# A change to a kernel

A Trainium2 kernel in Tile. Each change is traced through the code before it is run; then its result is given, and at the end why.

## The inputs

From the reference program:

~~~python
D_MODEL = 1024
BATCH = 1
SEQ = 2048
DEPTH = 1
PLE_DIM = 256
MLA_HEADS = 4
QK_NOPE_DIM = 128
QK_ROPE_DIM = 64
QK_HEAD_DIM = QK_NOPE_DIM + QK_ROPE_DIM
V_HEAD_DIM = 128
Q_LORA_RANK = 256
KV_LORA_RANK = 128
ROPE_THETA = 10000.0
MLA_WIDTH = MLA_HEADS * V_HEAD_DIM
Q_BLOCK = 128
MLSTM_HEADS = 4
MLSTM_HEAD_DIM = 128
MLSTM_WIDTH = MLSTM_HEADS * MLSTM_HEAD_DIM
CONV_WIDTH = 4
CHUNK = 64
D_MIX = MLA_WIDTH + MLSTM_WIDTH
IN_SIZES = (Q_LORA_RANK, KV_LORA_RANK, QK_ROPE_DIM, MLSTM_WIDTH, MLSTM_WIDTH, MLSTM_WIDTH, MLSTM_WIDTH, MLSTM_HEADS, MLSTM_HEADS)
D_IN = sum(IN_SIZES)
D_FF = ((8 * D_MODEL + 3 * 256 - 1) // (3 * 256)) * 256
EPS = 1e-6
kernel_name = "hymba_mla_mlstm_layer"
_drawn_inputs = setup_inputs
def setup_inputs(seed: int = 0) -> dict:
    key = jax.random.key(seed)
    ks = jax.random.split(key, 26)
    f32 = jnp.float32
    def nrm(k, shape, scale):
        return jax.random.normal(k, shape, f32) * scale
    def gain(k, shape):
        return 1.0 + 0.05 * jax.random.normal(k, shape, f32)
    L = DEPTH
    x = nrm(ks[0], (BATCH, SEQ, D_MODEL), 1.0)
    p = nrm(ks[1], (DEPTH, BATCH, SEQ, PLE_DIM), 1.0)
    offset = jax.random.randint(ks[2], (BATCH, 1), 0, 1024, dtype=jnp.int32)
    positions = (offset + jnp.arange(SEQ, dtype=jnp.int32)[None, :]).astype(jnp.int32)
    return {
        "x": x,
        "p": p,
        "positions": positions,
        "attn_pre_norm": gain(ks[3], (L, D_MODEL)),
        "attn_post_norm": gain(ks[4], (L, D_MODEL)),
        "w_in": nrm(ks[5], (L, D_MODEL, D_IN), D_MODEL ** -0.5),
        "q_norm": gain(ks[6], (L, Q_LORA_RANK)),
        "kv_norm": gain(ks[7], (L, KV_LORA_RANK)),
        "w_uq": nrm(ks[8], (L, Q_LORA_RANK, MLA_HEADS * QK_HEAD_DIM), Q_LORA_RANK ** -0.5),
        "w_ukv": nrm(ks[9], (L, KV_LORA_RANK, MLA_HEADS * (QK_NOPE_DIM + V_HEAD_DIM)), KV_LORA_RANK ** -0.5),
        "conv_w": nrm(ks[10], (L, CONV_WIDTH, 2 * MLSTM_WIDTH), CONV_WIDTH ** -0.5),
        "conv_b": nrm(ks[11], (L, 2 * MLSTM_WIDTH), 0.02),
        "gate_bias_i": nrm(ks[12], (L, MLSTM_HEADS), 0.1),
        "gate_bias_f": 3.0 + nrm(ks[13], (L, MLSTM_HEADS), 0.5),
        "mlstm_norm": gain(ks[14], (L, MLSTM_WIDTH)),
        "w_out": nrm(ks[15], (L, D_MIX, D_MODEL), D_MIX ** -0.5),
        "ffn_pre_norm": gain(ks[16], (L, D_MODEL)),
        "ffn_post_norm": gain(ks[17], (L, D_MODEL)),
        "w_gate": nrm(ks[18], (L, D_MODEL, D_FF), D_MODEL ** -0.5),
        "w_up": nrm(ks[19], (L, D_MODEL, D_FF), D_MODEL ** -0.5),
        "w_down": nrm(ks[20], (L, D_FF, D_MODEL), D_FF ** -0.5),
        "w_ple_proj": nrm(ks[21], (L, PLE_DIM, D_MODEL), PLE_DIM ** -0.5),
        "w_ple_gate": nrm(ks[22], (L, D_MODEL, D_MODEL), D_MODEL ** -0.5),
    }
def setup_inputs(seed=0):
    import zlib
    import numpy as np
    out = dict(_drawn_inputs(seed))
    spreads = {}
    factors = {'q_norm': 7.204,
     'kv_norm': 4.168,
     'conv_b': 28.607,
     'gate_bias_i': 200.0,
     'gate_bias_f': 30.832,
     'mlstm_norm': 8.0}
    for name, (base, spread) in spreads.items():
        noise = np.random.default_rng([zlib.crc32(name.encode()), seed]).standard_normal(out[name].shape)
        drawn = base * np.exp(spread * noise) if base else spread * noise
        out[name] = __import__('jax').numpy.asarray(drawn.astype(out[name].dtype))
    for name, factor in factors.items():
        out[name] = (out[name] * factor).astype(out[name].dtype)
    return out
~~~

## The kernel

This version passes the check below. Parts that the changes do not touch are left out, as marked.

~~~python
import functools
import math
from contextlib import ExitStack
import concourse.bass as bass
import concourse.tile as tile
from concourse import mybir
F32 = mybir.dt.float32
F32R = mybir.dt.float32r
I32 = mybir.dt.int32
AF = mybir.ActivationFunctionType
ALU = mybir.AluOpType
AX = mybir.AxisListType
# ... lines 13 to 15 left out
D = 1024
T = 2048
TB = 512
NB = T // TB
KD = D // P
# ... lines 21 to 34 left out
SHARED = dict(acc=6, tt=2, sq=1, ld=5, wr=4, st=2, xh=28, xl=28, wh=7, wl=7)
OWN = dict(raw=4, ct=7, ppl=5, ao=2, mq=2)
# ... lines 37 to 40 left out
def two_pi_parts():
# ... lines 42 to 45 left out
    for _ in range(6):
        e = math.floor(math.log2(float(rest)))
        step = Fraction(2) ** (e - 10)
        part = (rest // step) * step
        parts.append(float(part))
        rest -= part
    return parts
class Layer:
# ... lines 54 to 59 stand in the diff
    def tl(self, name, dt=F32):
        pool = self.shared if name in SHARED else self.g
        return pool.tile([P, TB + 3 if name == "raw" else TB], dt, name=name, bufs=SHARED.get(name) or OWN[name])
    def setup(self):
        nc, a = self.nc, self.a
        c = self.const = self.pool(self.ctx, "const")
        self.ones = c.tile([P, 1], F32, name="ones")
# ... lines 67 to 70 left out
        self.shared = self.pool(self.ctx, "tiles")
# ... lines 72 to 97 left out
        self.q_r = [dt([2, P, TB], F32, name=f"q_r{b}") for b in range(NB)]
        self.k_r = [dt([64, TB], F32, name=f"k_r{b}") for b in range(NB)]
        self.mix = [dt([2 * H, P, TB], F32, name=f"mix{b}") for b in range(NB)]
        self.y1 = [dt([KD, P, TB], F32, name=f"y1_{b}") for b in range(NB)]
        self.h1 = [dt([KD, P, TB], F32, name=f"h1_{b}") for b in range(NB)]
        self.h1op = [dt([7, P, TB], F32, name=f"h1op{k}") for k in range(4)]
        self.hfop = [[dt([7, P, TB], F32, name=f"hfop{i}_{m}") for m in range(KF // 2)] for i in range(2)]
# ... lines 105 to 111 stand in the diff
    def split(self, src, hi, lo, hi_eng="act", lo_eng="dve"):
        if hi_eng == "act":
            self.nc.scalar.copy(out=hi, in_=src)
        else:
            self.nc.vector.tensor_copy(out=hi, in_=src)
        self.tt(lo_eng, lo, src, hi.bitcast(F32), ALU.subtract)
    def mm3(self, out, w, x, start, stop, onto=False):
# ... lines 119 to 122 left out
    def rsqrt(self, pool, name, m, shape, v=None):
# ... lines 124 to 127 left out
        for _ in range(3):
# ... lines 129 to 137 left out
    def rms_begin(self, pool, acc, n, name="nrm"):
        nc = self.nc
        st = self.aux()
        for j in range(4):
            nc.tensor.matmul(st[:, j:j + 1], acc[:, j * P:(j + 1) * P], self.rmean[n], start=True, stop=True)
# ... lines 143 to 145 left out
    def along(self, ps, y):
        for j in range(4):
            self.nc.tensor.transpose(ps[:, j * P:(j + 1) * P], y[:, j:j + 1].broadcast_to([P, P]), self.ident)
    def rms_end(self, y, tag="acc"):
# ... lines 150 to 152 left out
        self.nc.scalar.copy(out=r, in_=rb)
        return r
    def defer(self, f, hooks=1):
        self.later.append([hooks, f])
    def rms_later(self, acc, n, then, hooks=1, lag=0):
        def begin():
            y = self.rms_begin(self.g, acc, n)
            f = lambda: then(self.rms_end(y))
            for _ in range(lag):
                f = lambda f=f: self.soon.append(f)
            self.soon.append(f)
        if hooks == int(hooks):
            self.defer(begin, hooks)
        else:
            self.defer(lambda: self.soon.append(begin), int(hooks))
    def run_later(self):
        due = []
        for x in self.later:
            x[0] -= 1
            if x[0] <= 0:
                due.append(x)
        self.later = [x for x in self.later if x[0] > 0]
        for _, f in due:
            f()
    def run_soon(self):
        todo, self.soon = self.soon, []
        for f in todo:
            f()
    def last(self, engine):
        engine = getattr(mybir.EngineType, engine)
        return next(i for i in reversed(self.nc.cur_bb.bb.instructions) if i.engine == engine)
    def after(self, engine):
        return self.tc.issue_after(self.last(engine))
    def behind(self):
        return self.after("PE")
    @staticmethod
    def spaced(steps, n):
        return [f for x in steps for f in [x] + (n - 1) * [lambda: None]]
    def tick(self):
# ... lines 192 to 197 stand in the diff
        self.marks = self.marks[-SLACK - 1:]
        mark = self.marks[0] if self.marks else None
        return ExitStack() if mark is None else self.tc.issue_after(mark)
    def bank(self):
        return self.ps.tile([P, TB], F32, name="ps")
    def aux(self):
        return self.psx.tile([P, TB], F32, name="psx")
    def square_sum(self, acc, src, first, eng="dve", tag="sq"):
        nc = self.nc
        if first:
            nc.scalar.activation(out=acc, in_=src, func=AF.Square)
            return
        sq = self.tl(tag)
        nc.scalar.activation(out=sq, in_=src, func=AF.Square)
        self.tt(eng, acc, acc, sq, ALU.add)
    def acc_tile(self):
        return self.tl("acc")
    def load(self, src, alt=False, tag=None, n=TB):
        t = self.tl(tag or ("ct" if alt else "ld"))
        self.nc.sync.dma_start(out=t[:, :n], in_=src)
        return t
    def x_pair(self, src, lo_eng="dve"):
        hi = self.tl("xh", F32R)
        lo = self.tl("xl", F32R)
        self.split(src, hi, lo, "act", lo_eng)
        return hi, lo
    def w_pair(self, src, n=TB, lo_eng="dve"):
        hi = self.tl("wh", F32R)
        lo = self.tl("wl", F32R)
        self.split(src[:, :n], hi[:, :n], lo[:, :n], "act", lo_eng)
        return hi, lo
    def w_load(self, src, n=TB):
        t = self.tl("wr")
        self.nc.sync.dma_start(out=t[:, :n], in_=src)
        return t
    def lead_first(self, get):
        st = self.xs = {}
        self.raws = {}
        self.ops = [[] for _ in range(7)]
        for n, k in enumerate(LEAD):
            x = self.raws[k] = get(k, 0, "ct" if n > 5 else "xl" if n % 2 else "xh")
            st[k, 0] = self.x_pair(x, "dve")
            self.ops[0 if k < 4 else 2].append(st[k, 0])
    def lead_second(self, get):
        ops, raws, st, tt = self.ops, self.raws, self.xs, self.tt
        late = {}
        def straight(kk):
            for k in (kk, 4 + kk):
                x = late[k] = get(k, 1, None)
                st[k, 1] = self.x_pair(x, "dve")
            ops[6].append(st[4 + kk, 1])
        def sums(kk):
            b11, b12, b21, b22 = raws[kk], late[kk], raws[4 + kk], late[4 + kk]
# ... lines 251 to 253 left out
            ops[1].append(self.x_pair(t2, "dve"))
            tt("dve", b12, b22, b12, ALU.subtract)
            ops[3].append(self.x_pair(b12, "dve"))
            ops[4].append(self.x_pair(t1))
            tt("dve", b21, b21, t2, ALU.subtract)
            ops[5].append(self.x_pair(b21))
        for n, (f, kk) in enumerate(((straight, 0), (straight, 1), (sums, 0), (straight, 2), (sums, 1), (straight, 3),
                                     (sums, 2), (sums, 3))):
# ... lines 262 to 266 left out
        return ops
    def w_ops(self, w1, w2, first):
        tt = self.tt
        a11, a12 = self.w_load(w1[:, 0:512]), self.w_load(w1[:, 512:1024])
        a21, a22 = self.w_load(w2[:, 0:512]), self.w_load(w2[:, 512:1024])
# ... lines 272 to 275 left out
        o0 = self.w_pair(a11)
        o2 = self.w_pair(a12)
        tt("dve", s2, s1, a11, ALU.subtract)
        def sixth():
            tt("dve", a12, a12, s2, ALU.subtract)
            return self.w_pair(a12)
        if first:
            o6 = sixth()
        o1 = self.w_pair(s2)
        o4 = self.w_pair(s1)
        tt("dve", a21, a11, a21, ALU.subtract)
        o3 = self.w_pair(a21)
        o5 = self.w_pair(a22)
        if not first:
            o6 = sixth()
        return [o0, o1, o2, o3, o4, o5, o6]
    def w_sum(self, w1, w2, n, dst):
        tt = self.tt
        a11, a12, a21, a22 = (self.load(w[:, z * n:(z + 1) * n], n=n)[:, :n] for w in (w1, w2) for z in range(2))
        s1, s2 = (self.tl("tt")[:, :n] for _ in range(2))
        tt("dve", s1, a21, a22, ALU.add)
        tt("dve", s2, s1, a11, ALU.subtract)
        tt("dve", a21, a11, a21, ALU.subtract)
        s4 = self.tl("sq")[:, :n]
        tt("dve", s4, a12, s2, ALU.subtract)
        for i, x in enumerate((a11, s2, a12, a21, s1, a22, s4)):
            self.nc.sync.dma_start(out=dst[i][:, :n], in_=x)
    def fed(self, hi, lo, src, n=TB):
        hi, lo = self.tl(hi, F32R), self.tl(lo, F32R)
        raw = lo.bitcast(F32)[:, :n]
        self.nc.sync.dma_start(out=raw, in_=src)
        self.nc.scalar.copy(out=hi[:, :n], in_=raw)
        self.tt("dve", lo[:, :n], raw, hi[:, :n].bitcast(F32), ALU.subtract)
        return hi, lo
    def w_fed(self, src, n):
        o = {i: self.fed("wh", "wl", src[i][:, :n], n) for i in FED}
        return [o[i] for i in range(7)]
    def x_sums(self, b11, b12, b21, b22, dst, t3, t4):
        tt, dma = self.tt, self.nc.sync.dma_start
# ... lines 315 to 319 left out
        dma(out=dst[4], in_=t1)
        tt("dve", t2, b22, t1, ALU.subtract)
        dma(out=dst[1], in_=t2)
        tt("dve", t3, b22, b12, ALU.subtract)
        dma(out=dst[3], in_=t3)
        tt("dve", t4, b21, t2, ALU.subtract)
        dma(out=dst[5], in_=t4)
# ... lines 327 to 337 stand in the diff
        seq = [(jb, j) for jb in jobs for j in range(1 if jb["lead"] else 0, len(jb["pairs"]))]
        after = dict(zip(map(id, jobs), jobs[1:]))
        state = {}
        if jobs[0]["lead"]:
            jb = jobs[0]
            self.straight_pair(*jb["pairs"][0], jb["lead"], jb["emit"], jb["place"])
        def feed(jb, i):
            if jb["ready"]:
                while not jb["ready"]():
                    if self.side:
                        self.side.pop(0)()
                    self.run_soon()
                    self.run_later()
            jb["xo"][i] = [self.fed("xh", "xl", src) for src in jb["feed"](i)]
        def step(m, i, bank, first=True):
            jb, j = seq[m]
            wo, xo, n = state[m]["w"], jb["xo"], jb["n"]
            with ExitStack() if order[0] is None else self.tc.issue_after(order[0]):
                for kk in range(n):
                    with self.paced():
                        s = slice(kk * P, (kk + 1) * P)
                        self.mm3(bank, (wo[i][0][:, s], wo[i][1][:, s]), xo[i][kk], first and kk == 0, kk == n - 1,
                                 not first)
            order[0] = self.last("PE")
            if id(jb) in after and j == len(jb["pairs"]) - 1:
                feed(after[id(jb)], i)
            with self.behind():
                self.tick()
                if i in (1, 3):
                    self.run_soon()
                if i == 4:
                    self.run_later()
        def part(m, i, t, bank):
            jb, j = seq[m]
            if not jb["sums"]:
                c = self.tl("ct")
                nc.scalar.copy(out=c, in_=bank)
                state[m][i, t] = c
                return
            kind, tiles = jb["sums"]
            if kind == "first" and (j, i, t) not in tiles:
                c = tiles[j, i, t] = self.tl("wr" if j == 0 else "ppl" if j == 1 or (j, i, t) == (3, 1, 0) else "ct")
                nc.scalar.copy(out=c, in_=bank)
# ... lines 381 to 383 left out
        def whole(m, i, t, bank):
            jb, j = seq[m]
            if jb["sums"]:
                part(m, i, t, bank)
                if jb["sums"][0] == "last":
                    jb["emit"](j, i, t, jb["sums"][1].pop((j, i, t)))
                return
            x = state[m].pop((i, t), None)
            c = jb["place"] and jb["place"](j, i, t)
            if c is None:
                c = self.tl("ct") if x is None else x
            if x is None:
                nc.scalar.copy(out=c, in_=bank)
            else:
                tt("dve", c, bank, x, ALU.add)
            out = state[m]["out"]
            out.append((i, t, c))
            if jb["late"]:
                if len(out) == 4:
                    for i, t, c in out:
                        jb["emit"](j, i, t, c)
            else:
# ... lines 406 to 413 stand in the diff
            part(m, 0, 0, s["a"])
        def p2(m):
            bank = self.bank()
            step(m, 2, bank)
            whole(m, 0, 0, bank)
        def p6(m):
            step(m, 1, state[m]["a"], False)
# ... lines 421 to 449 left out
        for m in range(1, final + 1):
# ... lines 451 to 459 left out
            with self.behind():
                self.run_soon()
                self.run_later()
        p5(final)
        whole(final, 1, 1, state[final]["b"])
        p4(final)
        p3(final)
        with self.behind():
            self.run_soon()
            self.run_later()
    def straight_pair(self, w1, w2, xs, emit, place):
        nc = self.nc
        w = {}
        for i, src in enumerate((w1, w2)):
            for z in range(2):
                w[i, z] = self.w_pair(self.w_load(src[:, z * 512:(z + 1) * 512]), lo_eng="dve")
        for t in range(2):
            ps = [self.bank() for _ in range(2)]
            for n, k in enumerate(LEAD):
                s = slice(k % 4 * P, (k % 4 + 1) * P)
                for i in range(2):
                    wh, wl = w[i, k // 4]
                    with self.paced():
                        self.mm3(ps[i], (wh[:, s], wl[:, s]), xs[k, t], n == 0, n == KD - 1)
                with self.behind():
                    if n not in (4, 7):
                        self.tick()
                    if n == 5:
                        self.run_soon()
                    if n == 7:
                        self.run_later()
            for i in (1, 0) if t else (0, 1):
                c = place and place(0, i, t)
                if c is None:
                    c = self.tl("ct")
                nc.scalar.copy(out=c, in_=ps[i])
                emit(0, i, t, c)
    def plain_ops(self, get):
        xs = {}
        for k in range(KD):
            for t in range(2):
                xs[k, t] = self.x_pair(get(k, t))
        return xs
    def plain(self, xs, w, emit):
        nc = self.nc
        for n in range(KD):
            ps = [self.bank() for _ in range(2)]
            for k0 in (0, 4):
                wh, wl = self.w_pair(self.w_load(w(n, k0)), lo_eng="dve")
                for k in range(k0, k0 + 4):
                    s = slice((k - k0) * P, (k - k0 + 1) * P)
                    for t in range(2):
                        self.mm3(ps[t], (wh[:, s], wl[:, s]), xs[k, t], k == 0, k == KD - 1)
                with self.behind():
                    self.run_soon()
                    if k0:
                        self.run_later()
            for t in range(2):
                emit(n, t, ps[t])
    def phase1(self):
        nc, a, V = self.nc, self.a, self.vecs
        st = ExitStack()
        with st:
            self.g = self.pool(st, "inp")
            self.ps = self.pool(st, "ps", bufs=8 - PSX, space=PSUM)
# ... lines 525 to 527 left out
            self.side = list(self.rope_steps())
# ... lines 529 to 531 left out
            x0, rs = self.lead(unit)
            def next_x(k, t, alt=False, tag=None):
                return self.load(a["xT"][k, :, (2 + t) * TB:(3 + t) * TB], alt, tag)
            scale = {}
            def next_stats():
                for t in range(2):
                    acc = self.acc_tile()
                    for k in range(KD):
                        self.square_sum(acc, next_x(k, t), k == 0, "dve")
                        yield
                    self.rms_later(acc, 1024, lambda r, t=t: scale.__setitem__(t, r), lag=3)
            self.lead_second(lambda k, t, tag: unit(x0[k, t], k, rs[t]))
            last = self.last("DVE")
            rest, self.side = self.side, []
            def behind(f):
                with self.tc.issue_after(last):
                    f()
            self.side = [lambda f=f: behind(f) for f in rest] + 21 * [lambda: None] + self.keys_values(0) + self.query_weights()
            halo = self.project(0, self.ops, None, next_stats(), self.xs)
            self.until(lambda: 1 in scale)
            get = lambda k, t, tag: unit(next_x(k, t, k >= 4, tag), k, scale[t])
            self.lead_first(get)
            self.lead_second(get)
            self.project(1, self.ops, halo, None, self.xs)
    def lead(self, unit):
        nc, a, g, V = self.nc, self.a, self.g, self.vecs
        w, n = {}, 4
        def weight(i, o):
            raw = self.w_load(a["w_in"][i][:, o * 512:(o + 1) * 512])
            if (i, o) == (3, 1):
                hi, lo = (self.tl("ct", F32R) for _ in range(2))
                self.split(raw, hi, lo, "act", "dve")
                return hi, lo
            return self.w_pair(raw, lo_eng="dve")
        pair = [(self.tl("xh", F32R), self.tl("xl", F32R)) for _ in range(KD)]
        rs, x0 = {}, {}
        rows = (7, 17, 13, 16, 6), (0, 4, 10, 2, 11, 12), (1, 5, 14, 3, 15)
        for name, at in zip(("ld", "xh", "xl"), rows):
            for i in at:
                x0[i % 10, i // 10] = self.tl(name)
        ps, acc, y = {}, {}, {}
        got = []
        def arrive(t, k):
# ... lines 575 to 577 left out
            got.append(self.last("SP"))
            if k == 0:
                acc[t] = self.tl("ct")
            if k or t:
                self.square_sum(acc[t], x, k == 0, tag="acc")
        def begin(t):
            y[t] = self.rms_begin(g, acc[t], 1024)
        def end(t):
            rs[t] = self.rms_end(y[t])
        def finish(t):
            for i in (2, 3, 0, 1):
                c = self.tl("ct")
                nc.vector.tensor_tensor(c, ps[t][i], rs[t], ALU.mult)
                self.latent(0, i, t, c)
        first = lambda: self.lead_first(lambda k, t, tag: unit(x0[k, t], k, rs[t]))
        todo = {(1, 1): lambda: (end(0), finish(0)), (1, 3): lambda: (begin(1), first()), (1, 5): lambda: end(1)}
        for t in range(2):
            ps[t] = [self.bank() for _ in range(n)]
            if t:
                for k in range(KD):
                    arrive(t, k)
                begin(0)
            for k in range(KD):
# ... lines 601 to 603 left out
                hi, lo = pair[k]
                nc.scalar.activation(out=hi, in_=x, func=AF.Copy, scale=V[:, k:k + 1])
                nc.vector.scalar_tensor_tensor(lo, x, V[:, k:k + 1], hi.bitcast(F32), ALU.mult, ALU.subtract)
                for i in range(n):
                    if t == 0 and k % 4 == 0:
                        w[i, k // 4] = weight(i, k // 4)
                        if (i, k) == (0, 0):
                            self.square_sum(acc[t], x, True)
                    s = slice(k % 4 * P, (k % 4 + 1) * P)
                    wi = w[i, k // 4]
                    self.mm3(ps[t][i], (wi[0][:, s], wi[1][:, s]), (hi, lo), k == 0, k == KD - 1)
                todo.get((t, k), lambda: None)()
                if t == 0 and k > 0 and len(self.side) > 3:
# ... lines 617 to 619 left out
    def latent(self, tb, i, t, c):
# ... lines 621 to 627 left out
        first = (b, kind) not in self.acc_l
        if first:
            self.acc_l[b, kind] = self.acc_tile()
        acc = self.acc_l[b, kind]
        self.square_sum(acc, c, first)
        if i == 2 or not first:
            def begin():
                self.y_l[b, kind] = self.rms_begin(self.g, acc, 128 if i == 2 else 256, "y" + kind)
            self.defer(begin, 1 + t)
    def put(self, ps, dst, tb, shape=None):
        c = self.tl("ld" if tb else "ct")
        self.nc.scalar.copy(out=c, in_=ps)
        self.nc.sync.dma_start(out=dst, in_=c if shape is None else c.rearrange("p (j d) -> p j d", j=shape))
    def keys_values(self, tb):
        nc, V = self.nc, self.vecs
        def normalise(t):
            b = 2 * tb + t
            x = self.load(self.lat_raw[b][2])
# ... lines 646 to 648 left out
            ps = self.aux()
            for j in range(4):
                nc.tensor.transpose(ps[:, j * P:(j + 1) * P], x[:, j * P:(j + 1) * P], self.ident)
            self.put(ps, self.c_t[b], tb)
        return [lambda: normalise(0), lambda: normalise(1)]
    def query_weights(self):
        nc, a = self.nc, self.a
        st = {}
        def fetch(name, i):
            st["raw"] = self.load(a[name][:, i * TB:(i + 1) * TB])
        def keys():
            st["k"] = [self.tl("tt", F32R) for _ in range(2)]
            self.split(st["raw"], *st["k"])
            fetch("w_uqT", 0)
        def heads(i):
            w = [self.tl("acc", F32R) for _ in range(2)]
# ... lines 665 to 667 left out
            ps = self.aux()
            for j in range(4):
                h = 2 * i + j // 2
                s, k = slice(j * P, (j + 1) * P), slice(h * P, (h + 1) * P)
                self.mm3(ps[:, s], (w[0][:, s], w[1][:, s]), (st["k"][0][:, k], st["k"][1][:, k]), True, True)
            self.put(ps, self.w_qk[:, i * TB:(i + 1) * TB], 0)
        return [lambda: fetch("w_ukT", 0), keys, lambda: heads(0), lambda: heads(1)]
    def value_weights(self):
        nc, a = self.nc, self.a
        st = {}
        todo = [(h, i) for h in range(H) for i in range(2)]
        def fetch(n):
            if n < len(todo):
                h, i = todo[n]
                raw = st["raw"] = self.tl("ld")
                src = a["w_out"][4 * i:4 * i + 4][:, :, h * P:(h + 1) * P]
                nc.sync.dma_start(out=raw.rearrange("p (n d) -> p n d", n=4), in_=src.rearrange("n p d -> p n d"))
        def values():
            st["v"] = [self.tl("tt", F32R) for _ in range(2)]
            self.split(st["raw"], *st["v"])
            fetch(0)
        def product(n):
            h, i = todo[n]
            w = self.tl("acc", F32R), self.tl("sq", F32R)
# ... lines 692 to 694 left out
            ps = self.aux()
            self.mm3(ps, (st["v"][0][:, s], st["v"][1][:, s]), w, True, True)
            self.put(ps, self.w_vo[i][:, :, s].rearrange("n p d -> p n d"), 1, 4)
        first = lambda: st.__setitem__("raw", self.load(a["w_uvT"]))
        return [first, values] + [lambda n=n: product(n) for n in range(len(todo))]
    def queries(self, tb):
        nc, a, V = self.nc, self.a, self.vecs
        st = {}
        def normalise(t):
            b = 2 * tb + t
            r = self.rms_end(self.y_l[b, "q"], "sq")
            st["x"] = []
            for i in range(2):
                x = self.load(self.lat_raw[b][i])
                nc.vector.scalar_tensor_tensor(x, x, V[:, 8 + i:9 + i], r, ALU.mult, ALU.mult)
                hi, lo = [self.tl("raw", F32R)[:, :TB] for _ in range(2)]
                self.split(x, hi, lo)
                st["x"].append((hi, lo))
        def fetch(i0):
            src = self.w_qk[:, i0 * 512:(i0 + 1) * 512] if i0 < 2 else a["w_uqr"]
            st["raw"] = self.load(src)
        def weight():
            st["w"] = [self.tl("acc", F32R) for _ in range(2)]
            self.split(st["raw"], *st["w"])
        def product(i):
            w = st["w"]
            ps = self.aux()
# ... lines 722 to 743 left out
        steps = []
# ... lines 745 to 773 left out
    def project(self, tb, xo, halo, stats, lead):
# ... lines 775 to 782 left out
        def place(j, n, t):
# ... lines 784 to 800 left out
        def emit(j, n, t, c):
# ... lines 802 to 834 left out
        self.strassen(xo, [(w[p], w[q]) for p, q in order], emit, lead, place)
# ... lines 836 to 838 left out
    def rope_steps(self):
        nc, a, g = self.nc, self.a, self.g
        v, stt, ts, tt = nc.vector, nc.vector.scalar_tensor_tensor, nc.vector.tensor_scalar, nc.vector.tensor_tensor
# ... lines 842 to 844 left out
        def load():
            ropec = m["ropec"] = g.tile([P, 1], F32, name="ropec")
            nc.scalar.dma_start(out=ropec, in_=a["ropec"])
            r, k, kl, kh = (self.tl("raw")[:, :TB] for _ in range(4))
            pos = k.bitcast(I32)
            for b in range(NB):
                nc.scalar.dma_start(out=pos[32 * b:32 * b + 32, :],
                                    in_=a["positions"][b * TB:(b + 1) * TB].partition_broadcast(32))
            v.tensor_copy(out=r, in_=pos)
            ts(r, r, ropec[:, 0:1], None, ALU.mult)
            m["t"] = r, k, kl, kh
# ... lines 856 to 884 left out
        def last():
# ... lines 886 to 896 left out
        st = ExitStack()
# ... lines 898 to 920 left out
    def gates(self):
# ... lines 922 to 928 left out
        for _ in range(2):
# ... lines 930 to 979 left out
        def turn():
# ... lines 981 to 985 left out
    def mlstm(self):
# ... lines 987 to 998 left out
        def load(b, h):
            half, t = divmod(b, 2)
            at = slice(t * TB, (t + 1) * TB)
            def fetch(name, src):
                x = self.tl(name)
                nc.sync.dma_start(out=x, in_=src)
                return x.rearrange("p (c l) -> p c l", l=P)
            r = slice(h * NC + 4 * b, h * NC + 4 * b + 4)
            mxb = fetch("wr", self.rd[0, r].rearrange("c l -> (c l)").partition_broadcast(P))
            inb = fetch("wr", self.rd[1, r].rearrange("c l -> (c l)").partition_broadcast(P))
            q, k = fetch("mq", self.qk[half][h, :, at]), fetch("st", self.qk[half][4 + h, :, at])
            vt, so = fetch("wl", self.vT[half][h, :, at]), fetch("wl", self.so[half][h, :, at])
            return q, k, vt, so, mxb, inb
        def ahead(n, got):
            b, h = units[n]
            q, k, vt, so, mxb, inb = got
            u = self.cols[:, 0, h * NC + 4 * b:h * NC + 4 * b + 4]
            va = self.vaug[n % 3]
            nc.gpsimd.tensor_tensor(mxb, mxb, self.mask2.unsqueeze(1).broadcast_to([P, 4, P]), ALU.add)
            for z in range(4):
                nc.scalar.activation(out=mxb[:, z], in_=mxb[:, z], func=AF.Exp, scale=-1.0, bias=u[:, z:z + 1])
            nc.gpsimd.tensor_tensor(inb, inb, q, ALU.mult)
            v_ps = bank()
            for z in range(4):
                nc.tensor.transpose(v_ps[:, z * P:(z + 1) * P], vt[:, z], self.ident)
            nc.scalar.copy(out=va[:, :, 0:128], in_=v_ps.rearrange("p (c d) -> p c d", d=P))
            return va
        ready = load(*units[0])
# ... lines 1027 to 1029 left out
        for n, (b, h) in enumerate(units):
            q, k, vt, so, mxb, inb = ready
            if n + 1 < len(units):
                ready = load(*units[n + 1])
# ... lines 1034 to 1050 left out
            hb = tile("tt")
            ss = g.tile([P, 4], F32, name="ss", bufs=2)
            mine = va
            for hh in range(2):
                two = (2 * hh, 2 * hh + 1)
                yield
                if hh == 1:
# ... lines 1058 to 1060 left out
                    if n + 1 < len(units):
                        va = ahead(n + 1, ready)
# ... lines 1063 to 1081 left out
            for z in range(4):
                sq = g.tile([P, P], F32, name="hsq", bufs=1)
                nc.scalar.activation(out=sq, in_=hb[:, z], func=AF.Square, accum_out=ss[:, z:z + 1])
# ... lines 1085 to 1097 left out
    def attention(self):
# ... lines 1099 to 1101 left out
        before = None
        kn, vn = [], []
        for h in range(H):
            for qb in reversed(range(NB)) if h == H - 1 else range(NB):
                if h == 0:
                    kn.append(self.fetch(self.c_n[qb], "xh", "xh"))
                    vn.append(self.fetch(self.c_t[qb], "xh", "xh"))
                if h == 0:
                    raw = self.tl("ld")
                    for z in range(2):
                        nc.sync.dma_start(out=raw[64 * z:64 * z + 64], in_=self.k_r[qb])
                    hi, lo = self.tl("xh", F32R), self.tl("xl", F32R)
                    self.split(raw, hi, lo, "act", "pool")
                    self.kr.append((hi, lo))
# ... lines 1116 to 1118 left out
        for _ in self.memory:
            pass
    def fetch(self, src, hi, lo):
        raw = self.load(src)
        hi, lo = self.tl(hi, F32R), self.tl(lo, F32R)
        self.split(raw, hi, lo, "act", "pool")
        return hi, lo
    def attend(self, h, qb, kn, vn, before):
# ... lines 1127 to 1129 left out
        raw = self.tl("ld")
# ... lines 1131 to 1133 left out
        nc.scalar.copy(out=qr, in_=raw)
# ... lines 1135 to 1141 left out
        for j in range(4):
            qs = slice(j * P, (j + 1) * P)
            scores = []
            for c in range(nch):
# ... lines 1146 to 1159 left out
                scores.append(s_ps[:, :w])
# ... lines 1161 to 1181 left out
        def weigh(part):
            if part == 0:
                o_ps.append(self.psO.tile([P, TB], F32, name="ps_o"))
            for kt in range(part * nch, (part + 1) * nch):
# ... lines 1186 to 1194 left out
                else:
                    th = self.tl("acc", F32R)
                    tl = self.tl("acc", F32R)
                    ph, pl = th[:, c0:], tl[:, c0:]
                    a0, b0 = c0, 0
                nc.scalar.copy(out=ph[:, b0:], in_=t_ps[:, c0:])
# ... lines 1201 to 1204 left out
                while self.credit >= 1.0:
                    self.credit -= 1.0
                    next(self.memory, None)
            if part == 2:
                r_ps = self.psT.tile([P, TB], F32, name="ps_t")
                self.along(r_ps, rs)
                nc.scalar.copy(out=o, in_=r_ps)
# ... lines 1212 to 1215 left out
    def phase3(self):
        nc, a, V = self.nc, self.a, self.vecs
        st = ExitStack()
        with st:
            self.g = self.pool(st, "ffn")
            self.ps = self.pool(st, "ps", bufs=8 - PSX, space=PSUM)
            self.psx = self.pool(st, "psx", bufs=PSX, space=PSUM)
            rf = {}
            self.h1_done, self.h2_done, self.r2 = 0, [0, 0], {}
            def straight(xs, w, tb, dst, accs):
                for t in range(2):
                    accs[2 * tb + t] = self.acc_tile()
                def emit(n, t, ps):
                    b = 2 * tb + t
                    c = self.tl("ct")
                    nc.scalar.copy(out=c, in_=ps)
                    nc.sync.dma_start(out=dst[b][n], in_=c)
                    self.square_sum(accs[b], c, n == 0, "dve")
                self.plain(xs, w, emit)
            acc1, held = {}, {}
            def first_norm(b, r):
                acc = self.acc_tile()
                def step(i):
# ... lines 1239 to 1242 left out
                    y = held[b, n] = self.load(self.y1[b][n], tag=tag)
                    x = self.load(a["xT"][n, :, b * TB:(b + 1) * TB], tag="ppl")
# ... lines 1245 to 1247 left out
                    self.square_sum(acc, y, i == 0, "dve")
                    if i == KD - 1:
                        self.rms_later(acc, 1024, lambda r: ready(b, r), 6 if b < 2 else b + 1)
                steps = [lambda n=n: step(n) for n in range(KD)]
                if b < 2:
                    self.side += self.spaced(steps, 2)
                else:
                    for f in steps:
                        f()
            def scaled(tb):
                def get(k, t, tag):
                    if 2 * tb + t == 2:
                        x = held[2 * tb + t, k]
                    else:
                        x = self.load(self.h1[2 * tb + t][k], k >= 4, tag)
                    nc.vector.scalar_tensor_tensor(x, x, V[:, 24 + k:25 + k], rf[2 * tb + t], ALU.mult, ALU.mult)
                    return x
                return get
            def ready(b, r):
                rf[b] = r
                if 0 in rf and 1 in rf and b < 2:
                    self.side += self.spaced([lambda kk=kk: self.h1_sums(kk, rf) for kk in range(4)], 9)
                    self.side += self.spaced(self.weight_sums(), 9)
                if b >= 2:
                    self.lead_first(scaled(1)) if b == 2 else self.lead_second(scaled(1))
            for tb in (1, 0):
                mixed = lambda k, t: self.load(self.mix[2 * tb + t][k], k % 2)
                w_out = lambda n, k0: a["w_out"][n][:, 512:1024] if k0 else self.w_vo[n // 4][n % 4]
                straight(self.plain_ops(mixed), w_out, tb, self.y1, acc1)
                for b in (2 * tb, 2 * tb + 1):
                    self.rms_later(acc1[b], 1024, lambda r, b=b: first_norm(b, r), 1 if tb else 2)
            self.until(lambda: 3 in rf)
            jobs = [self.gate_up(1, xo=self.ops, lead=self.xs),
                    self.gate_up(0, feed=lambda i: [x[i] for x in self.h1op],
# ... lines 1282 to 1293 stand in the diff
            self.run_later()
    def h1_sums(self, kk, rf):
        nc, V = self.nc, self.vecs
        def get(k, t):
            x = self.load(self.h1[t][k])
            nc.vector.scalar_tensor_tensor(x, x, V[:, 24 + k:25 + k], rf[t], ALU.mult, ALU.mult)
            return x
        b = [get(k, t) for k in (kk, 4 + kk) for t in range(2)]
        self.x_sums(*b, self.h1op[kk], b[1], self.tl("sq"))
        self.h1_done += 1
    def weight_sums(self):
        a = self.a
        steps = []
        for c, (k0, n) in enumerate(CHUNKS):
# ... lines 1308 to 1313 stand in the diff
        return self.a["w_down"][2 * j][:, s], self.a["w_down"][2 * j + 1][:, s]
    def gate_up(self, tb, **how):
        nc, a = self.nc, self.a
        half, got = {}, {}
        def emit(j, n, t, c):
            if n == 0:
                nc.scalar.activation(out=c, in_=c, func=AF.Silu)
            half[j, n, t] = c
            if (j, 1 - n, t) in half:
                s, u = half.pop((j, 0, t)), half.pop((j, 1, t))
                x = got[j, t] = self.tl("ppl" if t else "acc")
# ... lines 1325 to 1327 left out
                if all(i in got for i in quad):
                    b = [got.pop(i) for i in quad]
                    self.x_sums(*b, self.hfop[tb][m], b[1], self.tl("sq"))
        return self.job([(a["w_gate"][j], a["w_up"][j]) for j in range(KF)], emit, **how)
    def down(self, tb):
        nc, tiles, accs, got = self.nc, {}, {}, {0: 0, 1: 0}
        def emit(j, i, t, c):
# ... lines 1335 to 1340 left out
            if got[t] == KD:
                self.rms_later(accs[t], 1024, lambda r: self.second_norm(tb, t, r))
        jobs = []
        for c, (k0, n) in enumerate(CHUNKS):
            pairs = [self.down_pair(j, k0, n) for j in range(KD // 2)]
            jobs.append(self.job(
                pairs, emit, n=n, sums=("last" if c == 2 else "more" if c else "first", tiles),
                weights=lambda j, first, c=c, n=n: self.w_fed(self.w_sums[f"down{c}", j], n * P),
                feed=lambda i, k0=k0, n=n: [x[i] for x in self.hfop[tb][k0 // 2:k0 // 2 + n]]))
        return jobs
    def second_norm(self, tb, t, r):
# ... lines 1352 to 1356 left out
        def half(kk, z):
            for t in range(2):
                k, b = 4 * z + kk, 2 * tb + t
                y, h = self.load(self.y2[b][k]), self.load(self.h1[b][k], tag="acc" if tb else "tt")
# ... lines 1361 to 1364 left out
                    nc.sync.dma_start(out=self.h2[b][k], in_=y)
            if z and tb:
                b = [got[z, t] for z in range(2) for t in range(2)]
                nc.sync.dma_start(out=self.h2op[kk][7], in_=b[1])
                self.x_sums(*b, self.h2op[kk], self.tl("st"), self.tl("st"))
            self.h2_done[tb] += z
        steps = [lambda kk=kk, z=z: half(kk, z) for kk in range(4) for z in range(2)]
# ... lines 1372 to 1413 stand in the diff
                h = self.load(self.h2op[i][7] if tb else self.h2[b][i])
                nc.vector.tensor_tensor(c, c, h, ALU.add)
            else:
                xo = the["xo"]
                hi, lo = xo[0][i] if i < 4 else xo[6 if t else 2][i - 4]
# ... lines 1419 to 1433 stand in the diff
        k.setup()
        for i in range(1, phases + 1):
            getattr(k, f"phase{i}")()
        return k
def layout(inp):
    import numpy as np
# ... lines 1440 to 1446 left out
    a["xT"] = f(n["x"][0].T.reshape(KD, P, T))
    a["pT"] = f(n["p"][0, 0].T.reshape(2, P, T))
# ... lines 1449 to 1465 left out
    at = [k0 + 2 * m + z for k0, c in CHUNKS for z in range(2) for m in range(c)]
    a["w_down"] = f(tiles(n["w_down"][0]).reshape(KD, P, KF, P)[:, :, at].reshape(KD, P, DFF))
    a["w_ple_gate"] = f(tiles(n["w_ple_gate"][0]))
# ... lines 1469 to 1486 left out
def kernel(**inputs):
# ... lines 1488 to 1495 left out
    aps["outT"] = nc.dram_tensor("outT", (KD, P, T), F32, kind="ExternalOutput").ap()
# ... lines 1497 to 1501 left out
~~~

## The check

Each version is built for the chip and then run in the instruction-level simulator with its race detector on. The run must end, and the outputs must be finite and agree with the reference within bounds. A version can fail by a data race, a semaphore race, a deadlock, NaN or inf, wrong values, a read of memory that it has not written, or a refusal by the build. The simulator fills memory that was never written with NaN and refuses most reads of bytes that still belong to an earlier tile. Tile gives a tile its slot at its first write; tiles of one tag take their slots in the order in which the code first writes them, while other ready work may be reordered; a deadlock over slots is found when the kernel is built.

## Change 1, to the kernel above

~~~diff
--- before.py
+++ after.py
@@ -54,6 +54,7 @@
     def __init__(self, ctx, tc, a):
         self.ctx, self.tc, self.nc, self.a = ctx, tc, tc.nc, a
         self.later, self.soon, self.side, self.marks = [], [], [], []
+        self.beside, self.ticks = [], 0
     def pool(self, stack, name, bufs=1, space=None):
         kw = {} if space is None else {"space": space}
         return stack.enter_context(self.tc.tile_pool(name=name, bufs=bufs, reuse_waits="tile", **kw))
@@ -105,7 +106,7 @@
         self.h2op = [dt([8, P, TB], F32, name=f"h2op{k}") for k in range(4)]
         self.h2 = [dt([KD, P, TB], F32, name=f"h2_{b}") for b in range(2)]
         self.w_sums = {(w, j): dt([7, P, TB], F32, name=f"w_sums_{w}_{j}")
-                       for w in ("down0", "down1", "down2") for j in range(KD // 2)}
+                       for w in ("down0", "down1", "down2", "ple") for j in range(KD // 2)}
         self.y2 = [dt([KD, P, TB], F32, name=f"y2_{b}") for b in range(NB)]
     def tt(self, eng, out, x, y, op):
         (self.nc.gpsimd if eng == "pool" else self.nc.vector).tensor_tensor(out=out, in0=x, in1=y, op=op)
@@ -192,6 +193,9 @@
         before = self.last("PE")
         if self.side:
             self.side.pop(0)()
+        self.ticks += 1
+        if self.beside and self.ticks % 2:
+            self.beside.pop(0)()
         mark = self.last("PE")
         self.marks.append(None if mark is before else mark)
     def paced(self):
@@ -327,11 +331,11 @@
     def strassen(self, xo, pairs, emit, lead, place=None, late=False):
         self.stream([self.job(pairs, emit, xo=xo, lead=lead, place=place, late=late)])
     def job(self, pairs, emit, xo=None, lead=None, place=None, late=False, n=4, weights=None, feed=None,
-            begin=None, ready=None, sums=None):
+            hooks=None, ready=None, sums=None):
         if weights is None:
             weights = lambda j, first: self.w_ops(*pairs[j], first)
         return dict(pairs=pairs, emit=emit, xo=xo or [None] * 7, lead=lead, place=place, late=late, n=n,
-                    weights=weights, feed=feed, begin=begin, ready=ready, sums=sums)
+                    weights=weights, feed=feed, hooks=hooks or {}, ready=ready, sums=sums)
     def stream(self, jobs):
         nc, tt = self.nc, self.tt
         order = [None]
@@ -406,8 +410,7 @@
                 jb["emit"](j, i, t, c)
         def p1(m):
             jb, j = seq[m]
-            if j == 0 and jb["begin"]:
-                jb["begin"]()
+            jb["hooks"].get(j, lambda: None)()
             s = state[m] = dict(w=jb["weights"](j, m == 0), out=[])
             s["a"] = self.bank()
             step(m, 0, s["a"])
@@ -1282,12 +1285,21 @@
                                  ready=lambda: self.h1_done == 4)]
             for tb in (1, 0):
                 jobs += self.down(tb)
-            self.stream(jobs + [self.embed(1, feed=lambda i: [x[i] for x in self.h2op], ready=lambda: self.h2_done[1] == 4)])
-            self.until(lambda: self.h2_done[0] == 4)
+            one, begin = self.embed(1, feed=lambda i: [x[i] for x in self.h2op], ready=lambda: self.h2_done[1] == 4)
+            jobs[-1]["hooks"][2] = begin
+            zero, begin = self.embed(0)
+            one["hooks"][3] = begin
+            self.stream(jobs + [one])
+            while self.h2_done[0] < 4:
+                self.run_soon()
+                self.run_later()
+                if self.beside:
+                    self.beside.pop(0)()
             get = lambda k, t, tag: self.load(self.h2[t][k], k >= 4, tag)
             self.lead_first(get)
             self.lead_second(get)
-            self.stream([self.embed(0, xo=self.ops, lead=self.xs)])
+            zero["xo"], zero["lead"] = self.ops, self.xs
+            self.stream([zero])
     def until(self, ready):
         while not ready():
             self.run_soon()
@@ -1308,6 +1320,9 @@
             for j in range(KD // 2):
                 steps.append(lambda c=c, k0=k0, n=n, j=j: self.w_sum(
                     *self.down_pair(j, k0, n), n * P, self.w_sums[f"down{c}", j]))
+        for j in range(KD // 2):
+            steps.append(lambda j=j: self.w_sum(a["w_ple_gate"][2 * j], a["w_ple_gate"][2 * j + 1], TB,
+                                                self.w_sums["ple", j]))
         return steps
     def down_pair(self, j, k0, n):
         s = slice(k0 * P, (k0 + 2 * n) * P)
@@ -1372,42 +1387,38 @@
         if tb:
             self.side += self.spaced(steps, 8)
         else:
-            self.side[0:0] = steps
+            self.beside += steps
     def embed(self, tb, **how):
         nc, a = self.nc, self.a
         done, st, pp = {}, {}, {}
         last = KD // 2 - 1
         def embed_in(t, k):
-            x = self.load(a["pT"][k, :, (2 * tb + t) * TB:(2 * tb + t + 1) * TB])
-            pp[t, k] = hi, lo = self.tl("acc", F32R), self.tl("ppl", F32R)
+            x = self.load(a["pT"][k, :, (2 * tb + t) * TB:(2 * tb + t + 1) * TB], tag="tt")
+            pp[t, k] = hi, lo = self.tl("wr", F32R), self.tl("ppl", F32R)
             self.split(x, hi, lo)
         def weight(j):
             raw = self.load(a["w_ple_proj"][:, j * 512:(j + 1) * 512], tag="tt")
-            st["w"] = [self.tl(x, F32R) for x in ("sq", "ppl")]
+            st["w"] = [self.tl(x, F32R) for x in ("sq", "st")]
             self.split(raw, *st["w"])
-        def project(n, t):
+        def ahead(j, n, t):
             w = st["w"]
             ps = self.aux()
             for k in range(2):
                 s = slice((2 * n + k) * P, (2 * n + k + 1) * P)
                 self.mm3(ps, (w[0][:, s], w[1][:, s]), pp[t, k], k == 0, k == 1)
-            return ps
-        def ahead(n, t):
-            done[n, t] = self.tl("acc" if t else "ld")
-            nc.scalar.copy(out=done[n, t], in_=project(n, t))
+            y = done[j, n, t] = self.tl("acc")
+            nc.scalar.copy(out=y, in_=ps)
         def steps(j):
-            turn = ((0, 0), (1, 0), (1, 1), (0, 1)) if j == 0 else ((0, 0), (1, 1), (1, 0), (0, 1))
-            products = [lambda n=n, t=t: ahead(n, t) for n, t in turn]
-            return [lambda: weight(j)] + (products if j > tb else [])
+            turn = (0, 0), (1, 1), (1, 0), (0, 1)
+            return [lambda: weight(j)] + [lambda n=n, t=t: ahead(j, n, t) for n, t in turn]
         def begin():
             self.side += [lambda t=t, k=k: embed_in(t, k) for t in range(2) for k in range(2)] + steps(0)
         def emit(j, n, t, c):
             i = 2 * j + n
             b = 2 * tb + t
-            if "w" not in st:
-                for _ in range(5):
-                    self.side.pop(0)()
-            y = done.pop((n, t)) if (n, t) in done else project(n, t)
+            while (j, n, t) not in done:
+                self.side.pop(0)()
+            y = done.pop((j, n, t))
             nc.scalar.activation(out=c, in_=c, func=AF.Sigmoid)
             nc.vector.tensor_tensor(c, y, c, ALU.mult)
             if i < 4 and t == 1:
@@ -1419,15 +1430,12 @@
                 nc.vector.tensor_tensor(c, c, hi.bitcast(F32), ALU.add)
                 self.tt("dve", c, c, lo.bitcast(F32), ALU.add)
             nc.sync.dma_start(out=a["outT"][i, :, b * TB:(b + 1) * TB], in_=c)
-            if j < last and (n, t) == (0, 1):
+            if j < last and (n, t) == (0, 0):
                 self.side += steps(j + 1)
         w = a["w_ple_gate"]
-        the = self.job([(w[2 * j], w[2 * j + 1]) for j in range(KD // 2)], emit, late=True, **how)
-        if tb:
-            the["begin"] = begin
-        else:
-            begin()
-        return the
+        pairs = [(w[2 * j], w[2 * j + 1]) for j in range(KD // 2)]
+        the = self.job(pairs, emit, weights=lambda j, first: self.w_fed(self.w_sums["ple", j], TB), **how)
+        return the, begin
 def layer(tc, a, phases=3):
     with ExitStack() as ctx:
         k = Layer(ctx, tc, a)
~~~

### Trace

1. The diff in order.
 - `__init__`: adds `self.beside` and `self.ticks`.
 - `setup`: four more DRAM tiles `w_sums["ple", j]`, each [7, P, TB].
 - `tick`: every second tick also pops one `beside` entry.
 - `job`/`p1`: `begin` becomes a `hooks` dict keyed by pair index j.
 - `phase3`: `embed` returns a job and its `begin`. Embed 1's begin is hooked at j=2 of the last down job, embed 0's at j=3 of embed 1. The stream of embed 0 still gets `lead = self.xs`.
 - `weight_sums`: four more `w_sum` steps.
 - `second_norm`: tb=0 steps go to `beside`.
 - `embed`: the x load moves to tag `tt`; `hi` moves from `acc` to `wr`; one weight tile moves from `ppl` to `st`; every product goes through `ahead` into an `acc` tile; `late` goes; weights come from `w_fed`.

2. The ple weight sums. `w_sum(a["w_ple_gate"][2*j], a["w_ple_gate"][2*j+1], TB, ...)` slices 0:512 and 512:1024, the same halves that `w_ops` took. It writes dst[0..6] = a11, s2, a12, a21, s1, a22, s4, as for down. `w_fed` reads `src[i][:, :n]` with n=512, so it covers exactly the bytes written. `FED` itself is left out. Are the steps run before embed 1 reads? They go to `side` with the down sums, ahead of the second-norm and embed entries, and the list pops from the front. The order closes it.

3. The h2 wait. `while self.h2_done[0] < 4` pops `beside`, where tb=0's eight `half` steps now go. Each z=1 step adds 1, so four are reached. `run_soon` and `run_later` deliver `second_norm` itself if it is still pending. The Python loop ends.

4. Does `emit`'s `while (j, n, t) not in done: self.side.pop(0)()` ever pop an empty list? `steps(j+1)` is appended at `emit(j,0,0)`, and `p2` emits (0,0) through `whole(m, 0, 0, bank)`, before the other quadrants of that pair. Each pair's four products are therefore queued before pair j+1 emits. Embed 0's first pair comes from its `begin`, queued in embed 1. No empty pop shows.

5. Embed 1's `hi` in `wr` (4 slots). The "first" down job puts four `wr` tiles there for j=0. The "last" job pops them at its own j=0, and the hook is at j=2, so they are free. `ppl` has 5 slots: the four j=1 tiles are consumed with pair 1, and (3,1,0) keeps the fifth. Four are needed, so it fits. Embed 1's `w_fed` never calls `w_load`, so its weights ask for no `wr`.

6. Embed 0's `begin` at j=3 of embed 1. It appends four `embed_in` and five `steps(0)`. Would they queue ahead of embed 1's `steps(3)`, which still reads embed 1's `wr` tiles? `steps(3)` is appended at `emit(2,0,0)`, inside `p2` of pair 2. The hook runs in `p1` of pair 3. The loop that interleaves them is partly left out, but the printed end (p5, p4, p3 of the final pair trail) puts p1 and p2 at the front of a pair. On that order `steps(3)` comes first, and embed 0's four `wr` tiles take over embed 1's slots after its last products.

7. Are all four of embed 0's `hi` tiles written before its stream starts? Each `step` calls `tick` once, which pops one `side` entry, and a pair has seven products. After `emit(2,0,0)` in p2, five products of pair 2 and seven of pair 3 remain: at least 12 ticks. Queue to clear: at most three left of `steps(2)` (its weight and first product are already run, since that emit needed them), five of `steps(3)`, four `embed_in`: 12. Embed 1's emits also pop whatever they lack. So all four `embed_in` are issued by the end of `self.stream(jobs + [one])`. All four `wr` slots then hold `pp[t, k]` of embed 0.

8. How long are they held? `ahead` reads `pp[t, k]` for k = 0, 1 in every product, and products exist for j = 0..3. The last reader is in `steps(3)`, appended at embed 0's `emit(2,0,0)`. The four tiles cannot be released before that.

9. Who asks for `wr` in embed 0's stream? `zero["xo"], zero["lead"] = self.ops, self.xs`, and `stream` does `if jobs[0]["lead"]: ... self.straight_pair(*jb["pairs"][0], ...)`. That begins with `w[i, z] = self.w_pair(self.w_load(src[...]), lo_eng="dve")`, four times, and `w_load` is `t = self.tl("wr")`. The `weights=` argument with `w_fed` serves only `p1`, that is pairs 1 to 3; pair 0 still goes through `w_load`. The first such DMA needs a fifth `wr` slot out of four.

10. Can reordering free a slot? Releasing one needs embed 0's products up to j=3. Each writes an `acc` tile, 16 in all against `acc=6`, and an `acc` tile is released only after `nc.vector.tensor_tensor(c, y, c, ALU.mult)` in `emit`. That `c` for j=0 is copied from the banks which `straight_pair`'s matmuls fill, and those need the `w_load` tiles. The cycle: `wr` load waits for the release of `pp`; `pp` waits for later products; these wait for `acc` slots; the slots wait for the j=0 emits; these wait for the `wr` load. No reordering breaks it, since 16 exceeds 6. Before the change `hi` lived in `acc`, so `wr` was free for this lead pair.

11. Remaining places. `sq`/`st` for the projection weights: each is first written again only after the previous pair's products, and these are ahead in `side`. The matmul operands remain SBUF F32R tiles and `nc.scalar.copy` from PSUM to SBUF is legal; the Trainium skill's PSUM page gives ScalarE read access there. These change nothing about step 10.

12. Weighing. The `wr` cycle in embed 0's lead pair depends only on tag order and slot counts, so it holds on every schedule, and a slot deadlock is found at the build, before any value is computed. The hidden part of the stream loop could only alter how many ticks pass, and step 7's count leaves the four `embed_in` issued even in its tightest case. The forecast is a deadlock over the `wr` slots.

Verdict before the run: it deadlocks (chance of passing: 5 in 100).

### Result

The version deadlocked.

~~~text
DeadlockException: Deadlock detected!
Tile wr_25483 (needed by I-25484, InstDMACopy from kernel.py::235) is waiting for a slot of tag 'wr' (without tag= or offset=, a tile's tag is its name) of pool 'tiles' (bufs=4); all of that tag's slots are held by wr_25051, wr_25072, wr_25110, wr_25135.
Tile xl_25458 (needed by I-25460, InstTensorTensor from kernel.py::112) is waiting for a slot of tag 'xl' (without tag= or offset=, a tile's tag is its name) of pool 'tiles' (bufs=28); all of that tag's slots are held by xl_25302, xl_25308, xl_25314, xl_25320, xl_25326, xl_25329, xl_25332, xl_25338, xl_25344, xl_25350, xl_25356, xl_25362, xl_25368, xl_25376, xl_25381, xl_25385, xl_25390, xl_25396, xl_25402, xl_25410, xl_25415, xl_25419, xl_25424, xl_25430, xl_25436, xl_25444, xl_25449, xl_25453.
If the tiles on a line above must be live at the same time, raise bufs= for their tag or give some of them another tag.
  line 1505, in kernel: with tile.TileContext(nc, schedule_with_timeline_sim=True) as tc:
~~~

## Trying a fix

Step 9 found it: `wr_25483` is `straight_pair`'s first weight load, and the four `wr` holders are embed 0's `hi` tiles. The `xl_25458` line follows from it. A repair can load that pair's raw weights elsewhere; only this job may borrow `ld`.

~~~diff
--- before.py
+++ after.py
@@ -345,5 +345,5 @@
         if jobs[0]["lead"]:
             jb = jobs[0]
-            self.straight_pair(*jb["pairs"][0], jb["lead"], jb["emit"], jb["place"])
+            self.straight_pair(*jb["pairs"][0], jb["lead"], jb["emit"], jb["place"], jb.get("raw", "wr"))
         def feed(jb, i):
             if jb["ready"]:
@@ -471,10 +471,10 @@
             self.run_soon()
             self.run_later()
-    def straight_pair(self, w1, w2, xs, emit, place):
+    def straight_pair(self, w1, w2, xs, emit, place, raw):
         nc = self.nc
         w = {}
         for i, src in enumerate((w1, w2)):
             for z in range(2):
-                w[i, z] = self.w_pair(self.w_load(src[:, z * 512:(z + 1) * 512]), lo_eng="dve")
+                w[i, z] = self.w_pair(self.load(src[:, z * 512:(z + 1) * 512], tag=raw), lo_eng="dve")
         for t in range(2):
             ps = [self.bank() for _ in range(2)]
@@ -1299,5 +1299,5 @@
             self.lead_first(get)
             self.lead_second(get)
-            zero["xo"], zero["lead"] = self.ops, self.xs
+            zero["xo"], zero["lead"], zero["raw"] = self.ops, self.xs, "ld"
             self.stream([zero])
     def until(self, ready):
~~~

The lead operands hold at most four of five `ld` slots, and each raw weight leaves its slot once split, so the loads proceed and the straight matmuls later free `xl`. No slot is added. The new risk is a hidden second cycle: the last sums may hold `tt` while `weight` wants it, or products may wait on `acc`, where two old and four new tiles just fit six. A pass is more likely than not. Chance of passing: 75 in 100.

The patched version passed the check.

The run confirms that the build no longer deadlocks and the outputs agree; it was not run on a chip. The patch cures the fault for the check and keeps the change whole; the four lead loads now wait their turn among `ld` tiles. It does not prove "only this job may borrow `ld`": the other lead jobs were not tried with it. That the last sums hold `tt` guesses at lines 251 to 253.

## Why change 1 failed

A tile waits for a slot of its own tag, and a slot is free only after its tile's last use; the message itself states the wait. In the kernel before the change `hi` sat in `acc`, so nothing that outlived the lead pair held `wr`. The message names no `acc` tile; that arm of the cycle is read from the code.

On a chip. The build stops while the instructions are being ordered, so no program exists and nothing reaches a chip.

The trace in hindsight. The forecast was right. Steps 8 to 10 decided it, and the message confirms the blocked `wr` load.

Step 7's "at most three left of `steps(2)`" recounts: `emit(2,0,0)` needs only the weight and the first product, which leaves three of five. Its 12 ticks cannot be recounted in full, because the loop between pairs is left out.

Steps 6 and 7 rested on that left-out loop; the four held `wr` slots fit their conclusion. Step 3's loop did end: the message names embed 0's lead load, which the code writes after it. Step 2's `FED` stayed open in the failing version, which never reached the simulator; the patched version, which keeps it, passed there.

To carry over. When a tile is moved to another tag, list every user of that tag while the tile is live, including a special first pair that bypasses the job's own weight loader, and compare the live count with the slots. Where the count is higher, ask whether the last use of a tile that holds a slot depends on the tile that waits: only then is the wait a deadlock.
